# A change to a kernel

A Trainium2 kernel in Tile. Each change is traced through the code before it is run; then its result is given, and at the end why.

## The inputs

From the reference program:

~~~python
D_MODEL = 1024
BATCH = 1
SEQ = 256
DEPTH = 2
N_A_LAYERS = DEPTH // 2
N_B_LAYERS = DEPTH - N_A_LAYERS
D_FF = 2816
MACARON_WEIGHT = 0.5
D_RNN = D_MODEL
LRU_HEADS = 4
LRU_BLOCK = D_RNN // LRU_HEADS
CONV_WIDTH = 4
LRU_C = 8.0
N_HEADS = 8
HEAD_DIM = D_MODEL // N_HEADS
MOBA_BLOCK = 256
MOBA_TOPK = 3
Q_CHUNK = 16
N_BUCKETS = 32
MAX_DISTANCE = 128
RMS_EPS = 1e-6
kernel_name = "yoco_rglru_moba_macaron"
_drawn_inputs = setup_inputs
def setup_inputs(seed: int = 0) -> dict:
    key = jax.random.key(seed)
    ks = iter(jax.random.split(key, 64))
    def nrm(shape, scale):
        return jax.random.normal(next(ks), shape, jnp.float32) * scale
    def gain(shape):
        return 1.0 + nrm(shape, 0.05)
    d, f = D_MODEL, D_FF
    u = jax.random.uniform(next(ks), (N_A_LAYERS, D_RNN), jnp.float32, 0.9, 0.999)
    return {
        "x": nrm((BATCH, SEQ, d), 1.0),
        "ffn1_pre_g": gain((DEPTH, d)),
        "ffn1_post_g": gain((DEPTH, d)),
        "ffn1_w_gate": nrm((DEPTH, d, f), d ** -0.5),
        "ffn1_w_up": nrm((DEPTH, d, f), d ** -0.5),
        "ffn1_w_down": nrm((DEPTH, f, d), f ** -0.5),
        "ffn2_pre_g": gain((DEPTH, d)),
        "ffn2_post_g": gain((DEPTH, d)),
        "ffn2_w_gate": nrm((DEPTH, d, f), d ** -0.5),
        "ffn2_w_up": nrm((DEPTH, d, f), d ** -0.5),
        "ffn2_w_down": nrm((DEPTH, f, d), f ** -0.5),
        "mix_pre_g": gain((DEPTH, d)),
        "mix_post_g": gain((DEPTH, d)),
        "lru_w_in": nrm((N_A_LAYERS, d, 2 * D_RNN), d ** -0.5),
        "lru_b_in": nrm((N_A_LAYERS, 2 * D_RNN), 0.02),
        "lru_conv_w": nrm((N_A_LAYERS, CONV_WIDTH, D_RNN), CONV_WIDTH ** -0.5),
        "lru_conv_b": nrm((N_A_LAYERS, D_RNN), 0.02),
        "lru_w_r": nrm((N_A_LAYERS, LRU_HEADS, LRU_BLOCK, LRU_BLOCK), LRU_BLOCK ** -0.5),
        "lru_b_r": nrm((N_A_LAYERS, D_RNN), 0.02),
        "lru_w_i": nrm((N_A_LAYERS, LRU_HEADS, LRU_BLOCK, LRU_BLOCK), LRU_BLOCK ** -0.5),
        "lru_b_i": nrm((N_A_LAYERS, D_RNN), 0.02),
        "lru_lambda": jnp.log(u / (1.0 - u)),
        "lru_w_out": nrm((N_A_LAYERS, D_RNN, d), D_RNN ** -0.5),
        "lru_b_out": nrm((N_A_LAYERS, d), 0.02),
        "kv_norm_g": gain((d,)),
        "w_kv": nrm((d, 2 * N_HEADS * HEAD_DIM), d ** -0.5),
        "attn_w_q": nrm((N_B_LAYERS, d, N_HEADS * HEAD_DIM), d ** -0.5),
        "attn_w_o": nrm((N_B_LAYERS, N_HEADS * HEAD_DIM, d), (N_HEADS * HEAD_DIM) ** -0.5),
        "rel_bias": nrm((N_HEADS, N_BUCKETS), 0.5),
    }
def setup_inputs(seed=0):
    import zlib
    import numpy as np
    out = dict(_drawn_inputs(seed))
    spreads = {}
    factors = {'lru_b_r': 8.0, 'lru_b_i': 8.0}
    for name, (base, spread) in spreads.items():
        noise = np.random.default_rng([zlib.crc32(name.encode()), seed]).standard_normal(out[name].shape)
        drawn = base * np.exp(spread * noise) if base else spread * noise
        out[name] = __import__('jax').numpy.asarray(drawn.astype(out[name].dtype))
    for name, factor in factors.items():
        out[name] = (out[name] * factor).astype(out[name].dtype)
    return out
~~~

## The kernel

This version passes the check below.

~~~python
import math
from contextlib import ExitStack
import concourse.bass as bass
import concourse.tile as tile
from concourse import mybir
from concourse.masks import make_identity
from concourse._compat import with_exitstack
F32 = mybir.dt.float32
F32R = mybir.dt.float32r
BF16 = mybir.dt.bfloat16
AF = mybir.ActivationFunctionType
ALU = mybir.AluOpType
AX = mybir.AxisListType
P = 128
D = 1024
S = 256
NT = S // P
KD = D // P
FF = 2816
FC = 256
NFC = FF // FC
NH = 8
HD = 128
NB = 32
CW = 4
EPS = 1e-6
LRU_C = 8.0
WB = 512
NEG = -1.0e30
AHEAD = 4
WBUFS = 5
RBUFS = 3
KB1 = 12
KB2 = 8
class Prog:
    def __init__(self):
        self.steps = []
    def add(self, fn, *pieces):
        self.steps.append((fn, pieces))
    def run(self, prepare, ahead):
        order, seen = [], set()
        for _, pieces in self.steps:
            for p in pieces:
                if p not in seen:
                    seen.add(p)
                    order.append(p)
        at = {p: n for n, p in enumerate(order)}
        done = 0
        used = -1
        for fn, pieces in self.steps:
            for p in pieces:
                used = max(used, at[p])
            while done < len(order) and done <= used + ahead:
                prepare(order[done])
                done += 1
            fn()
@with_exitstack
def trunk_kernel(ctx, tc, t, out):
    nc = tc.nc
    cp = ctx.enter_context(tc.tile_pool(name="cp", bufs=1))
    wp = ctx.enter_context(tc.tile_pool(name="wp", bufs=WBUFS))
    ws = ctx.enter_context(tc.tile_pool(name="ws", bufs=2))
    ps = ctx.enter_context(tc.tile_pool(name="ps", bufs=2, space=bass.MemoryType.PSUM))
    prog = Prog()
    uid = [0]
    def nm(s):
        uid[0] += 1
        return f"{s}_{uid[0]}"
    def big(dtype=F32, shape=(P, D)):
        return ws.tile(list(shape), dtype, tag="big", name=nm("big"), bufs=11)
    def kb1(dtype=F32):
        return ws.tile([P, S], dtype, tag="kb1", name=nm("kb1"), bufs=KB1)
    def acc(tt):
        return ps.tile([P, D], F32, tag=f"acc{tt}", name=nm("acc"), bufs=1)
    def bank():
        return ps.tile([P, 512], F32, tag="bank", name=nm("bank"), bufs=2)
    def trb():
        return ps.tile([P, 512], F32, tag="trb", name=nm("trb"), bufs=2)
    def small(w=1):
        return ws.tile([P, w], F32, tag=f"small{w}", name=nm("small"), bufs=12)
    x0 = t["x"].rearrange("b s d -> (b s) d")
    x = []
    for tt in range(NT):
        xt = cp.tile([P, D], F32, tag=f"x{tt}", name=f"x{tt}")
        nc.sync.dma_start(xt, x0[tt * P:(tt + 1) * P, :])
        x.append(xt)
    ident = cp.tile([P, P], F32, tag="ident", name="ident")
    make_identity(nc, ident)
    mhalf = cp.tile([P, 1], F32, tag="mhalf", name="mhalf")
    nc.gpsimd.memset(mhalf, -0.5)
    rows = cp.tile([P, P], F32, tag="rows", name="rows")
    nc.vector.memset(rows, 0.0)
    lrow = cp.tile([P, P], F32, tag="lrow", name="lrow")
    nc.vector.memset(lrow, 0.0)
    col_of = {}
    at = 0
    for name, n in (("ffn1_pre_g", 16), ("mix_pre_g", 16), ("ffn2_pre_g", 16), ("kv_norm_g", 8),
                    ("lru_b_in", 16), ("lru_conv_w", 32), ("lru_conv_b", 8), ("lru_b_r", 8),
                    ("lru_b_i", 8)):
        a = t[name]
        if len(a.shape) == 1:
            src = a.rearrange("(k p) -> k p", p=P)
        elif len(a.shape) == 2:
            src = a.rearrange("l (k p) -> (l k) p", p=P)
        else:
            src = a.rearrange("l w (k p) -> (l w k) p", p=P)
        nc.scalar.dma_start(rows[at:at + n, :], src)
        col_of[name] = at
        at += n
    nc.scalar.dma_start(lrow[:KD, :], t["lru_lambda"].rearrange("l (k p) -> (l k) p", p=P))
    cols = cp.tile([P, 2, P], F32, tag="cols", name="cols")
    pc = trb()
    nc.tensor.transpose(pc[:, 0:P], rows, ident)
    nc.tensor.transpose(pc[:, P:2 * P], lrow, ident)
    nc.vector.tensor_copy(cols, pc[:, 0:2 * P].rearrange("p (a b) -> p a b", b=P))
    def col(name, i, n=1):
        c = col_of[name] + i
        return cols[:, 0, c:c + n]
    lam = cols[:, 1, 0:KD]
    sp = cp.tile([P, 6, KD], F32, tag="sp", name="sp")
    spp, spn = sp[:, 4, :], sp[:, 5, :]
    def lru_consts():
        e, z, z2, pl = sp[:, 0, :], sp[:, 1, :], sp[:, 2, :], sp[:, 3, :]
        nc.scalar.activation(e, lam, AF.Abs)
        nc.scalar.activation(e, e, AF.Exp, scale=-1.0)
        nc.vector.tensor_scalar(z, e, 2.0, None, op0=ALU.add)
        nc.vector.reciprocal(z, z)
        nc.vector.tensor_mul(z, e, z)
        nc.vector.tensor_mul(z2, z, z)
        nc.vector.memset(pl, 2.0 / 17.0)
        for c in (15, 13, 11, 9, 7, 5, 3, 1):
            nc.vector.tensor_mul(pl, pl, z2)
            nc.vector.tensor_scalar(pl, pl, 2.0 / c, None, op0=ALU.add)
        nc.vector.tensor_mul(pl, pl, z)
        nc.vector.tensor_scalar(z, lam, -1.0, 0.0, op0=ALU.mult, op1=ALU.max)
        nc.vector.tensor_add(pl, pl, z)
        nc.vector.tensor_scalar(spp, pl, LRU_C, None, op0=ALU.mult)
        nc.vector.tensor_scalar(spn, pl, -LRU_C, None, op0=ALU.mult)
    pieces = {}
    def prepare(key):
        kind = key[0]
        raw = wp.tile([P, 2048], F32, tag="raw", name=nm("raw"), bufs=RBUFS)
        if kind == "gu":
            _, gate, up, l, c, kh = key
            v = raw.rearrange("p (k g f) -> p k g f", k=4, g=2)
            for g, name in ((0, gate), (1, up)):
                src = t[name][l, kh * 512:(kh + 1) * 512, c * FC:(c + 1) * FC]
                nc.sync.dma_start(v[:, :, g, :], src.rearrange("(k p) f -> p k f", p=P))
        elif kind == "rows":
            _, name, l, k2 = key
            src = t[name][l, k2 * 256:(k2 + 1) * 256, :]
            nc.sync.dma_start(raw.rearrange("p (k f) -> p k f", k=2),
                              src.rearrange("(k p) f -> p k f", p=P))
        elif kind == "cols":
            _, name, l, c, kh = key
            a = t[name] if l is None else t[name][l]
            src = a[kh * 512:(kh + 1) * 512, c * WB:(c + 1) * WB]
            nc.sync.dma_start(raw.rearrange("p (k f) -> p k f", k=4),
                              src.rearrange("(k p) f -> p k f", p=P))
        else:
            _, name, l = key
            nc.sync.dma_start(raw.rearrange("p (k f) -> p k f", k=8),
                              t[name][l].rearrange("h (k p) j -> p (h k) j", p=P))
        hi = wp.tile([P, 2048], F32R, tag="whi", name=nm("whi"))
        lo = wp.tile([P, 2048], F32R, tag="wlo", name=nm("wlo"))
        nc.scalar.activation(hi, raw, AF.Copy)
        nc.vector.tensor_sub(lo, raw, hi.bitcast(F32))
        pieces[key] = (hi, lo)
    def mm3(o, a, b, start, stop):
        nc.tensor.matmul(o, a[0], b[0], start=start, stop=False)
        nc.tensor.matmul(o, a[0], b[1], start=False, stop=False)
        nc.tensor.matmul(o, a[1], b[0], start=False, stop=stop)
    def split(hi, lo, src):
        nc.scalar.activation(hi, src, AF.Copy)
        nc.vector.tensor_sub(lo, src, hi.bitcast(F32))
    def rstd_of(src, half):
        junk = ws.tile([P, D], BF16, tag="kb2", name=nm("junk"), bufs=KB2)
        ss, m, r = small(), small(), small()
        nc.scalar.activation(junk, src, AF.Square, accum_out=ss)
        f = 4.0 if half else 1.0
        nc.gpsimd.tensor_scalar(m, ss, f / D, f * EPS, op0=ALU.mult, op1=ALU.add)
        nc.gpsimd.tensor_tensor(r, m, mhalf, op=ALU.pow)
        return r
    def gain(name, l):
        g = ws.tile([P, D], F32, tag="gain", name=nm("gain"), bufs=2)
        a = t[name][l:l + 1, :]
        nc.sync.dma_start(g, a.broadcast_to([P, D]))
        return g
    def post(tt, src, g, half, split_out=None):
        r = rstd_of(src, half)
        for h in range(2):
            sl = slice(h * 512, (h + 1) * 512)
            y = ws.tile([P, 512], F32, tag="kb2", name=nm("y"), bufs=KB2)
            nc.vector.scalar_tensor_tensor(y, src[:, sl], r, g[:, sl], op0=ALU.mult, op1=ALU.mult)
            nc.vector.tensor_add(x[tt][:, sl], x[tt][:, sl], y)
            if split_out is not None:
                nc.sync.dma_start(split_out[:, sl], x[tt][:, sl])
    def pre(tt, name, i):
        hi, lo = big(F32R), big(F32R)
        for h in range(2):
            pt = trb()
            for k in range(4):
                kk = 4 * h + k
                nc.tensor.transpose(pt[:, k * P:(k + 1) * P], x[tt][:, kk * P:(kk + 1) * P], ident)
            xg = ws.tile([P, 512], F32, tag="kb2", name=nm("xg"), bufs=KB2)
            nc.vector.tensor_tensor(xg.rearrange("p (k s) -> p k s", k=4),
                                    pt.rearrange("p (k s) -> p k s", k=4),
                                    col(name, i * KD + 4 * h, 4).unsqueeze(2).to_broadcast([P, 4, P]),
                                    op=ALU.mult)
            sl = slice(h * 512, (h + 1) * 512)
            split(hi[:, sl], lo[:, sl], xg)
        r = rstd_of(x[tt], False)
        return (hi, lo), r
    def stat(a, k):
        return a[0][:, k * P:(k + 1) * P], a[1][:, k * P:(k + 1) * P]
    def ffn(which, l, pre_state, after):
        gate, up, down = (f"ffn{which}_w_{n}" for n in ("gate", "up", "down"))
        hT, psum_acc, gus, hid = {}, {}, {}, {}
        g = {}
        def load_gain():
            g[0] = gain(f"ffn{which}_post_g", l)
        prog.add(load_gain)
        def gu(c, tt):
            keys = [("gu", gate, up, l, c, kh) for kh in range(2)]
            def go():
                (xa, r) = pre_state[tt]
                b = bank()
                for kh in range(2):
                    w = pieces[keys[kh]]
                    wv = [a.rearrange("p (k f) -> p k f", k=4) for a in w]
                    for k in range(4):
                        mm3(b, stat(xa, 4 * kh + k), [a[:, k, :] for a in wv],
                            kh == 0 and k == 0, kh == 1 and k == 3)
                sl = ws.tile([P, FC], F32, tag="kb1", name=nm("sil"), bufs=KB1)
                hd = ws.tile([P, FC], F32, tag="kb1", name=nm("hid"), bufs=KB1)
                nc.scalar.activation(sl, b[:, 0:FC], AF.Silu, scale=r)
                nc.vector.scalar_tensor_tensor(hd, b[:, FC:], r, sl, op0=ALU.mult, op1=ALU.mult)
                hid[c, tt] = hd
            prog.add(go, *keys)
        def tr(c, tt):
            def go():
                pt = trb()
                hd = hid.pop((c, tt))
                for k in range(2):
                    nc.tensor.transpose(pt[:, k * P:(k + 1) * P], hd[:, k * P:(k + 1) * P], ident)
                hi = ws.tile([P, FC], F32R, tag="kb1", name=nm("hThi"), bufs=KB1)
                lo = ws.tile([P, FC], F32R, tag="kb1", name=nm("hTlo"), bufs=KB1)
                split(hi, lo, pt[:, 0:FC])
                hT[c, tt] = (hi, lo)
            prog.add(go)
        def dn(c, tt, ks=(0, 1)):
            key = ("rows", down, l, c)
            for k in ks:
                def go(k=k):
                    if c == 0 and k == 0:
                        psum_acc[tt] = acc(tt)
                    o = psum_acc[tt]
                    w = [a.rearrange("p (k f) -> p k f", k=2) for a in pieces[key]]
                    for h in range(2):
                        sl = slice(h * 512, (h + 1) * 512)
                        mm3(o[:, sl], stat(hT[c, tt], k), [a[:, k, sl] for a in w],
                            c == 0 and k == 0, c == NFC - 1 and k == 1)
                prog.add(go, key)
        L = NFC - 1
        order = [(0, 0), (1, 0), (0, 1), (1, 1)] + [(c, tt) for c in range(2, L) for tt in range(NT)]
        for n, u in enumerate(order):
            gu(*u)
            if n >= 1:
                tr(*order[n - 1])
            if n >= 2:
                dn(*order[n - 2])
        gu(L, 0)
        tr(L - 1, 1)
        dn(L - 1, 0, (0,))
        tr(L, 0)
        dn(L - 1, 0, (1,))
        dn(L, 0)
        prog.add(lambda: after(0, psum_acc[0], g[0]))
        gu(L, 1)
        dn(L - 1, 1, (0,))
        tr(L, 1)
        dn(L - 1, 1, (1,))
        dn(L, 1)
        prog.add(lambda: after(1, psum_acc[1], g[0]))
    def between(name, i, state, half=True):
        def after(tt, src, g):
            post(tt, src, g, half)
            state[tt] = pre(tt, name, i)
        return after
    def linear(name, l, c, tt, state, use):
        keys = [("cols", name, l, c, kh) for kh in range(2)]
        def go():
            xa, r = state[tt]
            b = bank()
            for kh in range(2):
                w = [a.rearrange("p (k f) -> p k f", k=4) for a in pieces[keys[kh]]]
                for k in range(4):
                    mm3(b, stat(xa, 4 * kh + k), [a[:, k, :] for a in w],
                        kh == 0 and k == 0, kh == 1 and k == 3)
            use(b, r)
        prog.add(go, *keys)
    def recurrent(l, state, after):
        st = {}
        def start():
            st["g"] = gain("mix_post_g", l)
            bo = ws.tile([P, D], F32, tag="gain", name=nm("bout"), bufs=2)
            nc.sync.dma_start(bo, t["lru_b_out"][l:l + 1, :].broadcast_to([P, D]))
            st["bo"] = bo
        prog.add(start)
        def proj(c, tt):
            def use(b, r):
                sb = ws.tile([P, WB], F32, tag="kb2", name=nm("psb"), bufs=KB2)
                nc.scalar.activation(sb, b, AF.Copy, scale=r)
                st["sb", c, tt] = sb
            linear("lru_w_in", l, c, tt, state, use)
        def turn(c):
            def go():
                st["pt", c] = []
                if c < 2:
                    xp = big(shape=(P, 4, S))
                    st["xp", c] = xp
                else:
                    st["ge", c] = big(shape=(P, 4, S))
                for b2 in range(2):
                    pt = trb().rearrange("p (c s) -> p c s", c=2)
                    for ci in range(2):
                        ct = 2 * b2 + ci
                        for tt in range(NT):
                            nc.tensor.transpose(pt[:, ci, tt * P:(tt + 1) * P],
                                                st["sb", c, tt][:, ct * P:(ct + 1) * P], ident)
                        bias = col("lru_b_in", 16 * l + 4 * c + ct)
                        if c < 2:
                            nc.scalar.activation(xp[:, ct, :], pt[:, ci, :], AF.Identity, bias=bias)
                        else:
                            nc.scalar.activation(st["ge", c][:, ct, :], pt[:, ci, :], AF.Gelu_apprx_tanh,
                                                 bias=bias)
            prog.add(go)
        def conv(c):
            def go():
                xp = st["xp", c]
                cv = big(shape=(P, 4, S))
                hi, lo = big(F32R, (P, 4, S)), big(F32R, (P, 4, S))
                for ct in range(4):
                    k = 4 * c + ct
                    wcol = [col("lru_conv_w", (l * CW + w) * KD + k) for w in range(CW)]
                    nc.scalar.activation(cv[:, ct, :], xp[:, ct, :], AF.Identity, scale=wcol[3],
                                         bias=col("lru_conv_b", l * KD + k))
                    for w in (2, 1, 0):
                        back = CW - 1 - w
                        nc.vector.scalar_tensor_tensor(cv[:, ct, back:], xp[:, ct, 0:S - back], wcol[w],
                                                       cv[:, ct, back:], op0=ALU.mult, op1=ALU.add)
                split(hi, lo, cv)
                st["cv", c], st["cvs", c] = cv, (hi, lo)
            prog.add(go)
        def gates(c):
            kr, ki = ("heads", "lru_w_r", l), ("heads", "lru_w_i", l)
            def go():
                rr, ii = big(shape=(P, 4, S)), big(shape=(P, 4, S))
                hi, lo = st["cvs", c]
                for hh in range(2):
                    h = 2 * c + hh
                    for jt in range(2):
                        b = bank().rearrange("p (g s) -> p g s", g=2)
                        for gi, key in ((0, kr), (1, ki)):
                            w = [a.rearrange("p (k f) -> p k f", k=8) for a in pieces[key]]
                            for kt in range(2):
                                mm3(b[:, gi, :], [a[:, 2 * h + kt, jt * P:(jt + 1) * P] for a in w],
                                    (hi[:, 2 * hh + kt, :], lo[:, 2 * hh + kt, :]), kt == 0, kt == 1)
                        ct = 2 * hh + jt
                        k = l * KD + 4 * c + ct
                        nc.scalar.activation(rr[:, ct, :], b[:, 0, :], AF.Sigmoid, bias=col("lru_b_r", k))
                        nc.scalar.activation(ii[:, ct, :], b[:, 1, :], AF.Sigmoid, bias=col("lru_b_i", k))
                st["r", c], st["i", c] = rr, ii
            prog.add(go, kr, ki)
        def scan(c):
            def go():
                rr, ii, cv = st["r", c], st["i", c], st["cv", c]
                th, a, u = big(shape=(P, 4, S)), big(shape=(P, 4, S)), ii
                nc.vector.tensor_mul(u, ii, cv)
                for ct in range(4):
                    k = 4 * c + ct
                    nc.scalar.activation(th[:, ct, :], rr[:, ct, :], AF.Tanh, scale=spp[:, k:k + 1])
                for ct in range(4):
                    k = 4 * c + ct
                    nc.scalar.activation(a[:, ct, :], rr[:, ct, :], AF.Exp, scale=spn[:, k:k + 1])
                a2 = rr
                nc.scalar.activation(a2, a, AF.Square)
                nc.vector.scalar_tensor_tensor(th, a2, 1.0, th, op0=ALU.add, op1=ALU.mult)
                nc.scalar.activation(th, th, AF.Sqrt)
                nc.vector.tensor_mul(u, u, th)
                h = cv
                for ct in range(4):
                    nc.vector.tensor_tensor_scan(h[:, ct, :], a[:, ct, :], u[:, ct, :], 0.0,
                                                 op0=ALU.mult, op1=ALU.add)
                st["h", c] = h
            prog.add(go)
        def gated(c):
            def go():
                h = st["h", c]
                hi, lo = big(F32R, (P, 4, S)), big(F32R, (P, 4, S))
                nc.vector.tensor_mul(h, h, st["ge", 2 + c])
                split(hi, lo, h)
                st["hs", c] = (hi, lo)
            prog.add(go)
        def o_proj(k, tt):
            key = ("rows", "lru_w_out", l, k // 2)
            def go():
                if k == 0:
                    st["acc", tt] = acc(tt)
                o = st["acc", tt]
                hi, lo = st["hs", k // 4]
                a = (hi[:, k % 4, tt * P:(tt + 1) * P], lo[:, k % 4, tt * P:(tt + 1) * P])
                w = [b.rearrange("p (k f) -> p k f", k=2) for b in pieces[key]]
                for h in range(2):
                    sl = slice(h * 512, (h + 1) * 512)
                    mm3(o[:, sl], a, [b[:, k % 2, sl] for b in w], k == 0, k == KD - 1)
            prog.add(go, key)
        def fin(tt):
            def go():
                m = big()
                nc.vector.tensor_add(m, st["acc", tt], st["bo"])
                after(tt, m, st["g"])
            prog.add(go)
        proj(0, 0)
        proj(0, 1)
        turn(0)
        proj(1, 0)
        conv(0)
        proj(1, 1)
        gates(0)
        turn(1)
        scan(0)
        proj(2, 0)
        conv(1)
        proj(2, 1)
        gates(1)
        turn(2)
        scan(1)
        proj(3, 0)
        gated(0)
        proj(3, 1)
        for k in range(2):
            for tt in range(NT):
                o_proj(k, tt)
        turn(3)
        for k in range(2, 4):
            for tt in range(NT):
                o_proj(k, tt)
        gated(1)
        for tt in range(NT):
            for k in range(4, 8):
                o_proj(k, tt)
            fin(tt)
    kvt = {}
    def shared_kv(state):
        def proj(c, tt):
            def use(b, r):
                if c < 2:
                    sb = ws.tile([P, WB], F32, tag="kb2", name=nm("psb"), bufs=KB2)
                    nc.scalar.activation(sb, b, AF.Copy, scale=r)
                    kvt["sb", c, tt] = sb
                else:
                    if (c, tt) == (2, 0):
                        kvt["v"] = [big() for _ in range(NT)]
                    sl = slice((c - 2) * WB, (c - 1) * WB)
                    nc.scalar.activation(kvt["v"][tt][:, sl], b, AF.Copy, scale=r)
            linear("w_kv", None, c, tt, state, use)
        def turn(c):
            def go():
                kt = big(shape=(P, 4, S))
                for b2 in range(2):
                    pt = trb().rearrange("p (c s) -> p c s", c=2)
                    for ci in range(2):
                        ct = 2 * b2 + ci
                        for tt in range(NT):
                            nc.tensor.transpose(pt[:, ci, tt * P:(tt + 1) * P],
                                                kvt["sb", c, tt][:, ct * P:(ct + 1) * P], ident)
                    nc.vector.tensor_copy(kt[:, 2 * b2:2 * b2 + 2, :], pt)
                kvt["k", c] = kt
            prog.add(go)
        proj(0, 0)
        proj(1, 0)
        proj(0, 1)
        proj(1, 1)
        turn(0)
        proj(2, 0)
        turn(1)
        proj(2, 1)
        proj(3, 0)
        proj(3, 1)
    tb = cp.tile([P, NH, S], F32, tag="tb", name="tb")
    def bias_tables():
        Y = 512
        oh = big(shape=(P, Y))
        nc.scalar.dma_start(oh[:NB, 0:Y], t["onehot"])
        rb = small(8)
        nc.scalar.dma_start(rb[:NB, 0:NH], t["rel_bias"].rearrange("h b -> b h"))
        b = bank()
        nc.tensor.matmul(b[:NH, :], rb[:NB, 0:NH], oh[:NB, 0:Y], start=True, stop=True)
        rr = big(shape=(P, Y))
        nc.vector.memset(rr[:NH, S:], NEG)
        nc.vector.tensor_copy(rr[:NH, 0:S], b[:NH, 0:S])
        dp = ctx.enter_context(tc.tile_pool(name="dp", bufs=1, space=bass.MemoryType.DRAM))
        scratch = dp.tile([NH, P, Y], F32, tag="skew", name="skew")
        nc.scalar.dma_start(scratch, rr[:NH, 0:Y].unsqueeze(1).to_broadcast([NH, P, Y]))
        src = bass.AP(tensor=scratch.tensor, offset=scratch.offset + 127,
                      ap=[[Y - 1, P], [P * Y, NH], [1, S]])
        nc.scalar.dma_start(tb, src)
    def attention(j, l, state, after):
        st = {}
        scale = HD ** -0.5
        def start():
            st["g"] = gain("mix_post_g", l)
        prog.add(start)
        def proj(c, tt):
            def use(b, r):
                sb = ws.tile([P, WB], F32, tag="kb2", name=nm("psb"), bufs=KB2)
                nc.scalar.activation(sb, b, AF.Copy, scale=r)
                st["sb", c, tt] = sb
            linear("attn_w_q", j, c, tt, state, use)
        def turn(c, b2):
            def go():
                pt = trb().rearrange("p (c s) -> p c s", c=2)
                for ci in range(2):
                    ct = 2 * b2 + ci
                    for tt in range(NT):
                        nc.tensor.transpose(pt[:, ci, tt * P:(tt + 1) * P],
                                            st["sb", c, tt][:, ct * P:(ct + 1) * P], ident)
                hi = ws.tile([P, 2, S], F32R, tag="kb2", name=nm("qhi"), bufs=KB2)
                lo = ws.tile([P, 2, S], F32R, tag="kb2", name=nm("qlo"), bufs=KB2)
                split(hi, lo, pt)
                st["q", 4 * c + 2 * b2] = (hi[:, 0, :], lo[:, 0, :])
                st["q", 4 * c + 2 * b2 + 1] = (hi[:, 1, :], lo[:, 1, :])
            prog.add(go)
        def scores(h, ti):
            def go():
                w = (ti + 1) * P
                b = bank()
                q = [a[:, ti * P:(ti + 1) * P] for a in st["q", h]]
                if ti == 0:
                    st["k", h] = kb1(F32R), kb1(F32R)
                    split(*st["k", h], kvt["k", h // 4][:, h % 4, :])
                kk = [a[:, 0:w] for a in st["k", h]]
                mm3(b[:, 0:w], q, kk, True, True)
                s = ws.tile([P, S], F32, tag="kb1", name=nm("s"), bufs=KB1)
                nc.vector.scalar_tensor_tensor(s[:, 0:w], b[:, 0:w], scale, tb[:, h, S - w:],
                                               op0=ALU.mult, op1=ALU.add)
                mx, sm, ri = small(), small(), small()
                nc.vector.tensor_reduce(mx, s[:, 0:w], axis=AX.X, op=ALU.max, negate=True)
                nc.scalar.activation(s[:, 0:w], s[:, 0:w], AF.Exp, bias=mx, accum_out=sm)
                nc.vector.reciprocal(ri, sm)
                nc.vector.tensor_scalar(s[:, 0:w], s[:, 0:w], ri, None, op0=ALU.mult)
                st["p", h, ti] = s
            prog.add(go)
        def mix(h):
            def go():
                pt = trb()
                p0, p1 = st["p", h, 0], st["p", h, 1]
                nc.tensor.transpose(pt[:, 0:P], p0[:, 0:P], ident)
                nc.tensor.transpose(pt[:, P:2 * P], p1[:, 0:P], ident)
                nc.tensor.transpose(pt[:, 2 * P:3 * P], p1[:, P:2 * P], ident)
                hi = ws.tile([P, 3 * P], F32R, tag="kb2", name=nm("pThi"), bufs=KB2)
                lo = ws.tile([P, 3 * P], F32R, tag="kb2", name=nm("pTlo"), bufs=KB2)
                split(hi, lo, pt[:, 0:3 * P])
                b = bank()
                vs = kb1(F32R), kb1(F32R)
                for jt in range(2):
                    sl = slice(jt * HD, (jt + 1) * HD)
                    split(vs[0][:, sl], vs[1][:, sl], kvt["v"][jt][:, h * HD:(h + 1) * HD])
                v = [[a[:, jt * HD:(jt + 1) * HD] for a in vs] for jt in range(2)]
                mm3(b[:, 0:S], v[0], (hi[:, 0:S], lo[:, 0:S]), True, False)
                mm3(b[:, P:S], v[1], (hi[:, S:], lo[:, S:]), False, True)
                oh = ws.tile([P, S], F32R, tag="kb1", name=nm("ohi"), bufs=KB1)
                ol = ws.tile([P, S], F32R, tag="kb1", name=nm("olo"), bufs=KB1)
                split(oh, ol, b[:, 0:S])
                st["o", h] = (oh, ol)
            prog.add(go)
        def o_proj(h, tt):
            key = ("rows", "attn_w_o", j, h // 2)
            def go():
                if h == 0:
                    st["acc", tt] = acc(tt)
                o = st["acc", tt]
                a = [b[:, tt * P:(tt + 1) * P] for b in st["o", h]]
                w = [b.rearrange("p (k f) -> p k f", k=2) for b in pieces[key]]
                for hf in range(2):
                    sl = slice(hf * 512, (hf + 1) * 512)
                    mm3(o[:, sl], a, [b[:, h % 2, sl] for b in w], h == 0, h == NH - 1)
            prog.add(go, key)
        proj(0, 0)
        proj(0, 1)
        turn(0, 0)
        turn(0, 1)
        proj(1, 0)
        for h in (0, 1):
            scores(h, 0)
            scores(h, 1)
        proj(1, 1)
        mix(0)
        mix(1)
        turn(1, 0)
        turn(1, 1)
        for h in range(2, 8):
            scores(h, 0)
            scores(h, 1)
            for tt in range(NT):
                o_proj(h - 2, tt)
            mix(h)
        for tt in range(NT):
            o_proj(6, tt)
            o_proj(7, tt)
            prog.add(lambda tt=tt: after(tt, st["acc", tt], st["g"]))
    s1 = {}
    def begin():
        for tt in range(NT):
            s1[tt] = pre(tt, "ffn1_pre_g", 0)
        lru_consts()
        bias_tables()
    prog.add(begin)
    s2, s3, s4, s5, s6, s7 = ({} for _ in range(6))
    ffn(1, 0, s1, between("mix_pre_g", 0, s2))
    recurrent(0, s2, between("ffn2_pre_g", 0, s3, half=False))
    ffn(2, 0, s3, between("kv_norm_g", 0, s4))
    shared_kv(s4)
    prog.add(lambda: s5.update({tt: pre(tt, "ffn1_pre_g", 1) for tt in range(NT)}))
    ffn(1, 1, s5, between("mix_pre_g", 1, s6))
    attention(0, 1, s6, between("ffn2_pre_g", 1, s7, half=False))
    def last(tt, src, g):
        post(tt, src, g, True, out.rearrange("b s d -> (b s) d")[tt * P:(tt + 1) * P, :])
    ffn(2, 1, s7, last)
    prog.run(prepare, AHEAD)
_INS = ["x", "ffn1_pre_g", "ffn1_post_g", "ffn1_w_gate", "ffn1_w_up", "ffn1_w_down",
        "ffn2_pre_g", "ffn2_post_g", "ffn2_w_gate", "ffn2_w_up", "ffn2_w_down",
        "mix_pre_g", "mix_post_g", "lru_w_in", "lru_b_in", "lru_conv_w", "lru_conv_b",
        "lru_w_r", "lru_b_r", "lru_w_i", "lru_b_i", "lru_lambda", "lru_w_out", "lru_b_out",
        "kv_norm_g", "w_kv", "attn_w_q", "attn_w_o", "rel_bias"]
_OUTS = [((1, S, D), "float32")]
def _onehot():
    import numpy as np
    n = np.maximum(255 - np.arange(512), 0)
    exact = NB // 2
    nf = np.maximum(n, 1).astype(np.float32)
    large = exact + (np.log(nf / np.float32(exact)) / np.float32(math.log(128 / exact))
                     * np.float32(NB - exact)).astype(np.int32)
    bucket = np.where(n < exact, n, np.minimum(large, NB - 1))
    return (np.arange(NB)[:, None] == bucket[None, :]).astype(np.float32)
def kernel(**inputs):
    import numpy as _np
    import concourse.bacc as _bacc
    import concourse.tile as _tile
    from concourse import mybir as _mybir
    from concourse.bass_utils import run_bass_kernel_spmd as _run
    nc = _bacc.Bacc("TRN2", target_bir_lowering=False, num_devices=1)
    arrays, args = {}, {}
    given = {name: inputs[name] for name in _INS}
    given["onehot"] = _onehot()
    for name, a in given.items():
        a = _np.ascontiguousarray(a)
        arrays[f"in_{name}_dram"] = a
        args[name] = nc.dram_tensor(f"in_{name}_dram", a.shape, _mybir.dt.from_np(a.dtype),
                                    kind="ExternalInput").ap()
    outs = []
    for i, (shape, dtype) in enumerate(_OUTS):
        dt = _mybir.dt.from_np(_np.dtype(dtype))
        outs.append(nc.dram_tensor(f"out_{i}_dram", shape, dt, kind="ExternalOutput").ap())
    with _tile.TileContext(nc) as tc:
        trunk_kernel(tc, args, *outs)
    r = _run(nc, [arrays], core_ids=[0])
    got = tuple(r.results[0][f"out_{i}_dram"] for i in range(len(_OUTS)))
    return got[0]
~~~

## The check

Each version is built for the chip and then run in the instruction-level simulator with its race detector on. The run must end, and the outputs must be finite and agree with the reference within bounds. A version can fail by a data race, a semaphore race, a deadlock, NaN or inf, wrong values, a read of memory that it has not written, or a refusal by the build. The simulator fills memory that was never written with NaN and refuses most reads of bytes that still belong to an earlier tile. Tile gives a tile its slot at its first write; tiles of one tag take their slots in the order in which the code first writes them, while other ready work may be reordered; a deadlock over slots is found when the kernel is built.

## Change 1, to the kernel above

~~~diff
--- before.py
+++ after.py
@@ -29,9 +29,11 @@
 NEG = -1.0e30
 AHEAD = 4
 WBUFS = 5
-RBUFS = 3
+RBUFS = 5
+SPLIT = 512
+BIGS = 14
 KB1 = 12
-KB2 = 8
+KB2 = 6
 class Prog:
     def __init__(self):
         self.steps = []
@@ -67,7 +69,7 @@
         uid[0] += 1
         return f"{s}_{uid[0]}"
     def big(dtype=F32, shape=(P, D)):
-        return ws.tile(list(shape), dtype, tag="big", name=nm("big"), bufs=11)
+        return ws.tile(list(shape), dtype, tag="big", name=nm("big"), bufs=BIGS)
     def kb1(dtype=F32):
         return ws.tile([P, S], dtype, tag="kb1", name=nm("kb1"), bufs=KB1)
     def acc(tt):
@@ -88,38 +90,34 @@
     make_identity(nc, ident)
     mhalf = cp.tile([P, 1], F32, tag="mhalf", name="mhalf")
     nc.gpsimd.memset(mhalf, -0.5)
-    rows = cp.tile([P, P], F32, tag="rows", name="rows")
-    nc.vector.memset(rows, 0.0)
-    lrow = cp.tile([P, P], F32, tag="lrow", name="lrow")
-    nc.vector.memset(lrow, 0.0)
     col_of = {}
-    at = 0
-    for name, n in (("ffn1_pre_g", 16), ("mix_pre_g", 16), ("ffn2_pre_g", 16), ("kv_norm_g", 8),
-                    ("lru_b_in", 16), ("lru_conv_w", 32), ("lru_conv_b", 8), ("lru_b_r", 8),
-                    ("lru_b_i", 8)):
-        a = t[name]
-        if len(a.shape) == 1:
-            src = a.rearrange("(k p) -> k p", p=P)
-        elif len(a.shape) == 2:
-            src = a.rearrange("l (k p) -> (l k) p", p=P)
-        else:
-            src = a.rearrange("l w (k p) -> (l w k) p", p=P)
-        nc.scalar.dma_start(rows[at:at + n, :], src)
-        col_of[name] = at
-        at += n
-    nc.scalar.dma_start(lrow[:KD, :], t["lru_lambda"].rearrange("l (k p) -> (l k) p", p=P))
-    cols = cp.tile([P, 2, P], F32, tag="cols", name="cols")
-    pc = trb()
-    nc.tensor.transpose(pc[:, 0:P], rows, ident)
-    nc.tensor.transpose(pc[:, P:2 * P], lrow, ident)
-    nc.vector.tensor_copy(cols, pc[:, 0:2 * P].rearrange("p (a b) -> p a b", b=P))
+    cols = {}
+    def load_rows(tag, names):
+        rows = cp.tile([P, P], F32, tag="rows", name=nm("rows"))
+        nc.vector.memset(rows, 0.0)
+        at = 0
+        for name, n in names:
+            a = t[name]
+            if len(a.shape) == 1:
+                src = a.rearrange("(k p) -> k p", p=P)
+            elif len(a.shape) == 2:
+                src = a.rearrange("l (k p) -> (l k) p", p=P)
+            else:
+                src = a.rearrange("l w (k p) -> (l w k) p", p=P)
+            nc.scalar.dma_start(rows[at:at + n, :], src)
+            col_of[name] = (tag, at)
+            at += n
+        cols[tag] = cp.tile([P, P], F32, tag=f"cols{tag}", name=nm("cols"))
+        pc = trb()
+        nc.tensor.transpose(pc[:, 0:P], rows, ident)
+        nc.vector.tensor_copy(cols[tag], pc[:, 0:P])
     def col(name, i, n=1):
-        c = col_of[name] + i
-        return cols[:, 0, c:c + n]
-    lam = cols[:, 1, 0:KD]
+        tag, c = col_of[name]
+        return cols[tag][:, c + i:c + i + n]
     sp = cp.tile([P, 6, KD], F32, tag="sp", name="sp")
     spp, spn = sp[:, 4, :], sp[:, 5, :]
     def lru_consts():
+        lam = col("lru_lambda", 0, KD)
         e, z, z2, pl = sp[:, 0, :], sp[:, 1, :], sp[:, 2, :], sp[:, 3, :]
         nc.scalar.activation(e, lam, AF.Abs)
         nc.scalar.activation(e, e, AF.Exp, scale=-1.0)
@@ -134,37 +132,43 @@
         nc.vector.tensor_mul(pl, pl, z)
         nc.vector.tensor_scalar(z, lam, -1.0, 0.0, op0=ALU.mult, op1=ALU.max)
         nc.vector.tensor_add(pl, pl, z)
-        nc.vector.tensor_scalar(spp, pl, LRU_C, None, op0=ALU.mult)
+        nc.vector.tensor_scalar(spp, pl, LRU_C / 2, None, op0=ALU.mult)
         nc.vector.tensor_scalar(spn, pl, -LRU_C, None, op0=ALU.mult)
     pieces = {}
     def prepare(key):
         kind = key[0]
-        raw = wp.tile([P, 2048], F32, tag="raw", name=nm("raw"), bufs=RBUFS)
-        if kind == "gu":
-            _, gate, up, l, c, kh = key
-            v = raw.rearrange("p (k g f) -> p k g f", k=4, g=2)
-            for g, name in ((0, gate), (1, up)):
-                src = t[name][l, kh * 512:(kh + 1) * 512, c * FC:(c + 1) * FC]
-                nc.sync.dma_start(v[:, :, g, :], src.rearrange("(k p) f -> p k f", p=P))
-        elif kind == "rows":
-            _, name, l, k2 = key
-            src = t[name][l, k2 * 256:(k2 + 1) * 256, :]
-            nc.sync.dma_start(raw.rearrange("p (k f) -> p k f", k=2),
-                              src.rearrange("(k p) f -> p k f", p=P))
-        elif kind == "cols":
-            _, name, l, c, kh = key
-            a = t[name] if l is None else t[name][l]
-            src = a[kh * 512:(kh + 1) * 512, c * WB:(c + 1) * WB]
-            nc.sync.dma_start(raw.rearrange("p (k f) -> p k f", k=4),
-                              src.rearrange("(k p) f -> p k f", p=P))
-        else:
-            _, name, l = key
-            nc.sync.dma_start(raw.rearrange("p (k f) -> p k f", k=8),
-                              t[name][l].rearrange("h (k p) j -> p (h k) j", p=P))
         hi = wp.tile([P, 2048], F32R, tag="whi", name=nm("whi"))
         lo = wp.tile([P, 2048], F32R, tag="wlo", name=nm("wlo"))
-        nc.scalar.activation(hi, raw, AF.Copy)
-        nc.vector.tensor_sub(lo, raw, hi.bitcast(F32))
+        for half in range(2):
+            raw = wp.tile([P, 1024], F32, tag="raw", name=nm("raw"), bufs=RBUFS)
+            if kind == "gu":
+                _, gate, up, l, c, kh = key
+                src = t[up if half else gate][l, kh * 512:(kh + 1) * 512, c * FC:(c + 1) * FC]
+                src = src.rearrange("(k p) f -> p k f", p=P)
+                sub, n = [a.rearrange("p (k g f) -> p k g f", k=4, g=2)[:, :, half, :] for a in (hi, lo)], 4
+            else:
+                sub = [a[:, half * 1024:(half + 1) * 1024] for a in (hi, lo)]
+                if kind == "rows":
+                    _, name, l, k2 = key
+                    k = 2 * k2 + half
+                    src, n = t[name][l, k * P:(k + 1) * P, :].rearrange("p (k f) -> p k f", k=4), 4
+                elif kind == "cols":
+                    _, name, l, c, kh = key
+                    a = t[name] if l is None else t[name][l]
+                    k = 4 * kh + 2 * half
+                    src = a[k * P:(k + 2) * P, c * WB:(c + 1) * WB].rearrange("(k p) f -> p k f", p=P)
+                    n = 2
+                else:
+                    _, name, l = key
+                    src = t[name][l, 2 * half:2 * half + 2].rearrange("h (k p) j -> p (h k) j", p=P)
+                    n = 4
+                sub = [a.rearrange("p (k f) -> p k f", k=n) for a in sub]
+            rv = raw.rearrange("p (k f) -> p k f", k=n)
+            nc.sync.dma_start(rv, src)
+            for q in range(0, n, n // 2):
+                sl = slice(q, q + n // 2)
+                nc.scalar.activation(sub[0][:, sl, :], rv[:, sl, :], AF.Copy)
+                nc.vector.tensor_sub(sub[1][:, sl, :], rv[:, sl, :], sub[0][:, sl, :].bitcast(F32))
         pieces[key] = (hi, lo)
     def mm3(o, a, b, start, stop):
         nc.tensor.matmul(o, a[0], b[0], start=start, stop=False)
@@ -213,7 +217,7 @@
         return (hi, lo), r
     def stat(a, k):
         return a[0][:, k * P:(k + 1) * P], a[1][:, k * P:(k + 1) * P]
-    def ffn(which, l, pre_state, after):
+    def ffn(which, l, pre_state, after, middle=None):
         gate, up, down = (f"ffn{which}_w_{n}" for n in ("gate", "up", "down"))
         hT, psum_acc, gus, hid = {}, {}, {}, {}
         g = {}
@@ -264,6 +268,8 @@
         L = NFC - 1
         order = [(0, 0), (1, 0), (0, 1), (1, 1)] + [(c, tt) for c in range(2, L) for tt in range(NT)]
         for n, u in enumerate(order):
+            if n == 6 and middle is not None:
+                prog.add(middle)
             gu(*u)
             if n >= 1:
                 tr(*order[n - 1])
@@ -375,22 +381,23 @@
         def scan(c):
             def go():
                 rr, ii, cv = st["r", c], st["i", c], st["cv", c]
-                th, a, u = big(shape=(P, 4, S)), big(shape=(P, 4, S)), ii
+                s, q, u = big(shape=(P, 4, S)), big(shape=(P, 4, S)), ii
                 nc.vector.tensor_mul(u, ii, cv)
                 for ct in range(4):
                     k = 4 * c + ct
-                    nc.scalar.activation(th[:, ct, :], rr[:, ct, :], AF.Tanh, scale=spp[:, k:k + 1])
+                    nc.scalar.activation(s[:, ct, :], rr[:, ct, :], AF.Sigmoid, scale=spn[:, k:k + 1])
                 for ct in range(4):
                     k = 4 * c + ct
-                    nc.scalar.activation(a[:, ct, :], rr[:, ct, :], AF.Exp, scale=spn[:, k:k + 1])
-                a2 = rr
-                nc.scalar.activation(a2, a, AF.Square)
-                nc.vector.scalar_tensor_tensor(th, a2, 1.0, th, op0=ALU.add, op1=ALU.mult)
-                nc.scalar.activation(th, th, AF.Sqrt)
-                nc.vector.tensor_mul(u, u, th)
+                    nc.scalar.activation(rr[:, ct, :], rr[:, ct, :], AF.Tanh, scale=spp[:, k:k + 1])
+                nc.vector.tensor_scalar(q, s, -1.0, 1.0, op0=ALU.mult, op1=ALU.add)
+                nc.vector.reciprocal(q, q)
+                nc.vector.tensor_mul(u, u, q)
+                nc.vector.tensor_mul(s, s, q)
+                nc.scalar.activation(rr, rr, AF.Sqrt)
+                nc.vector.tensor_mul(u, u, rr)
                 h = cv
                 for ct in range(4):
-                    nc.vector.tensor_tensor_scan(h[:, ct, :], a[:, ct, :], u[:, ct, :], 0.0,
+                    nc.vector.tensor_tensor_scan(h[:, ct, :], s[:, ct, :], u[:, ct, :], 0.0,
                                                  op0=ALU.mult, op1=ALU.add)
                 st["h", c] = h
             prog.add(go)
@@ -422,28 +429,25 @@
                 after(tt, m, st["g"])
             prog.add(go)
         proj(0, 0)
+        proj(1, 0)
         proj(0, 1)
         turn(0)
-        proj(1, 0)
         conv(0)
         proj(1, 1)
+        turn(1)
         gates(0)
-        turn(1)
+        conv(1)
+        proj(2, 0)
         scan(0)
-        proj(2, 0)
-        conv(1)
+        gates(1)
         proj(2, 1)
-        gates(1)
+        scan(1)
         turn(2)
-        scan(1)
         proj(3, 0)
+        proj(3, 1)
         gated(0)
-        proj(3, 1)
-        for k in range(2):
-            for tt in range(NT):
-                o_proj(k, tt)
         turn(3)
-        for k in range(2, 4):
+        for k in range(4):
             for tt in range(NT):
                 o_proj(k, tt)
         gated(1)
@@ -460,10 +464,9 @@
                     nc.scalar.activation(sb, b, AF.Copy, scale=r)
                     kvt["sb", c, tt] = sb
                 else:
-                    if (c, tt) == (2, 0):
-                        kvt["v"] = [big() for _ in range(NT)]
-                    sl = slice((c - 2) * WB, (c - 1) * WB)
-                    nc.scalar.activation(kvt["v"][tt][:, sl], b, AF.Copy, scale=r)
+                    if tt == 0:
+                        kvt["v", c - 2] = big(shape=(P, NT, WB))
+                    nc.scalar.activation(kvt["v", c - 2][:, tt, :], b, AF.Copy, scale=r)
             linear("w_kv", None, c, tt, state, use)
         def turn(c):
             def go():
@@ -478,17 +481,8 @@
                     nc.vector.tensor_copy(kt[:, 2 * b2:2 * b2 + 2, :], pt)
                 kvt["k", c] = kt
             prog.add(go)
-        proj(0, 0)
-        proj(1, 0)
-        proj(0, 1)
-        proj(1, 1)
-        turn(0)
-        proj(2, 0)
-        turn(1)
-        proj(2, 1)
-        proj(3, 0)
-        proj(3, 1)
-    tb = cp.tile([P, NH, S], F32, tag="tb", name="tb")
+        return proj, turn
+    tb = []
     def bias_tables():
         Y = 512
         oh = big(shape=(P, Y))
@@ -503,10 +497,12 @@
         dp = ctx.enter_context(tc.tile_pool(name="dp", bufs=1, space=bass.MemoryType.DRAM))
         scratch = dp.tile([NH, P, Y], F32, tag="skew", name="skew")
         nc.scalar.dma_start(scratch, rr[:NH, 0:Y].unsqueeze(1).to_broadcast([NH, P, Y]))
-        src = bass.AP(tensor=scratch.tensor, offset=scratch.offset + 127,
-                      ap=[[Y - 1, P], [P * Y, NH], [1, S]])
-        nc.scalar.dma_start(tb, src)
-    def attention(j, l, state, after):
+        for q in range(2):
+            src = bass.AP(tensor=scratch.tensor, offset=scratch.offset + 127 + 4 * q * P * Y,
+                          ap=[[Y - 1, P], [P * Y, 4], [1, S]])
+            tb.append(big(shape=(P, 4, S)))
+            nc.scalar.dma_start(tb[q], src)
+    def attention(j, l, state, kv_state, after):
         st = {}
         scale = HD ** -0.5
         def start():
@@ -520,14 +516,15 @@
             linear("attn_w_q", j, c, tt, state, use)
         def turn(c, b2):
             def go():
+                if b2 == 0:
+                    st["qs", c] = big(F32R, (P, 4, S)), big(F32R, (P, 4, S))
                 pt = trb().rearrange("p (c s) -> p c s", c=2)
                 for ci in range(2):
                     ct = 2 * b2 + ci
                     for tt in range(NT):
                         nc.tensor.transpose(pt[:, ci, tt * P:(tt + 1) * P],
                                             st["sb", c, tt][:, ct * P:(ct + 1) * P], ident)
-                hi = ws.tile([P, 2, S], F32R, tag="kb2", name=nm("qhi"), bufs=KB2)
-                lo = ws.tile([P, 2, S], F32R, tag="kb2", name=nm("qlo"), bufs=KB2)
+                hi, lo = [a[:, 2 * b2:2 * b2 + 2, :] for a in st["qs", c]]
                 split(hi, lo, pt)
                 st["q", 4 * c + 2 * b2] = (hi[:, 0, :], lo[:, 0, :])
                 st["q", 4 * c + 2 * b2 + 1] = (hi[:, 1, :], lo[:, 1, :])
@@ -543,7 +540,7 @@
                 kk = [a[:, 0:w] for a in st["k", h]]
                 mm3(b[:, 0:w], q, kk, True, True)
                 s = ws.tile([P, S], F32, tag="kb1", name=nm("s"), bufs=KB1)
-                nc.vector.scalar_tensor_tensor(s[:, 0:w], b[:, 0:w], scale, tb[:, h, S - w:],
+                nc.vector.scalar_tensor_tensor(s[:, 0:w], b[:, 0:w], scale, tb[h // 4][:, h % 4, S - w:],
                                                op0=ALU.mult, op1=ALU.add)
                 mx, sm, ri = small(), small(), small()
                 nc.vector.tensor_reduce(mx, s[:, 0:w], axis=AX.X, op=ALU.max, negate=True)
@@ -566,14 +563,14 @@
                 vs = kb1(F32R), kb1(F32R)
                 for jt in range(2):
                     sl = slice(jt * HD, (jt + 1) * HD)
-                    split(vs[0][:, sl], vs[1][:, sl], kvt["v"][jt][:, h * HD:(h + 1) * HD])
+                    split(vs[0][:, sl], vs[1][:, sl], kvt["v", h // 4][:, jt, h % 4 * HD:(h % 4 + 1) * HD])
                 v = [[a[:, jt * HD:(jt + 1) * HD] for a in vs] for jt in range(2)]
                 mm3(b[:, 0:S], v[0], (hi[:, 0:S], lo[:, 0:S]), True, False)
                 mm3(b[:, P:S], v[1], (hi[:, S:], lo[:, S:]), False, True)
-                oh = ws.tile([P, S], F32R, tag="kb1", name=nm("ohi"), bufs=KB1)
-                ol = ws.tile([P, S], F32R, tag="kb1", name=nm("olo"), bufs=KB1)
-                split(oh, ol, b[:, 0:S])
-                st["o", h] = (oh, ol)
+                if h % 4 == 0:
+                    st["os", h // 4] = big(F32R, (P, 4, S)), big(F32R, (P, 4, S))
+                st["o", h] = [a[:, h % 4, :] for a in st["os", h // 4]]
+                split(*st["o", h], b[:, 0:S])
             prog.add(go)
         def o_proj(h, tt):
             key = ("rows", "attn_w_o", j, h // 2)
@@ -587,44 +584,71 @@
                     sl = slice(hf * 512, (hf + 1) * 512)
                     mm3(o[:, sl], a, [b[:, h % 2, sl] for b in w], h == 0, h == NH - 1)
             prog.add(go, key)
+        kv_proj, kv_turn = shared_kv(kv_state)
+        def kv(c):
+            kv_proj(c, 0)
+            kv_proj(c, 1)
+            if c < 2:
+                kv_turn(c)
+        def both_scores(h):
+            scores(h, 0)
+            scores(h, 1)
+        kv(0)
+        kv(2)
         proj(0, 0)
         proj(0, 1)
         turn(0, 0)
         turn(0, 1)
+        both_scores(0)
+        both_scores(1)
         proj(1, 0)
-        for h in (0, 1):
+        proj(1, 1)
+        turn(1, 0)
+        turn(1, 1)
+        both_scores(2)
+        both_scores(3)
+        kv_proj(1, 0)
+        mix(0)
+        kv_proj(1, 1)
+        mix(1)
+        kv_turn(1)
+        kv_proj(3, 0)
+        mix(2)
+        kv_proj(3, 1)
+        for h in range(4, 8):
             scores(h, 0)
             scores(h, 1)
-        proj(1, 1)
-        mix(0)
-        mix(1)
-        turn(1, 0)
-        turn(1, 1)
-        for h in range(2, 8):
-            scores(h, 0)
-            scores(h, 1)
-            for tt in range(NT):
-                o_proj(h - 2, tt)
-            mix(h)
-        for tt in range(NT):
-            o_proj(6, tt)
-            o_proj(7, tt)
-            prog.add(lambda tt=tt: after(tt, st["acc", tt], st["g"]))
-    s1 = {}
+            o_proj(h - 4, 0)
+            o_proj(h - 4, 1)
+            mix(h - 1)
+        o_proj(4, 0)
+        mix(7)
+        for h in range(5, 8):
+            o_proj(h, 0)
+        prog.add(lambda: after(0, st["acc", 0], st["g"]))
+        for h in range(4, 8):
+            o_proj(h, 1)
+        prog.add(lambda: after(1, st["acc", 1], st["g"]))
+    s1, s2, s3, s4, s5, s6, s7 = ({} for _ in range(7))
     def begin():
+        load_rows("first", (("ffn1_pre_g", 16),))
         for tt in range(NT):
             s1[tt] = pre(tt, "ffn1_pre_g", 0)
+    begin()
+    def later():
+        load_rows("rest", (("mix_pre_g", 16), ("ffn2_pre_g", 16), ("kv_norm_g", 8), ("lru_b_in", 16),
+                           ("lru_conv_w", 32), ("lru_conv_b", 8), ("lru_b_r", 8), ("lru_b_i", 8),
+                           ("lru_lambda", 8)))
         lru_consts()
-        bias_tables()
-    prog.add(begin)
-    s2, s3, s4, s5, s6, s7 = ({} for _ in range(6))
-    ffn(1, 0, s1, between("mix_pre_g", 0, s2))
+    def both(tt, src, g):
+        post(tt, src, g, True)
+        s5[tt] = pre(tt, "ffn1_pre_g", 1)
+        s4[tt] = pre(tt, "kv_norm_g", 0)
+    ffn(1, 0, s1, between("mix_pre_g", 0, s2), later)
     recurrent(0, s2, between("ffn2_pre_g", 0, s3, half=False))
-    ffn(2, 0, s3, between("kv_norm_g", 0, s4))
-    shared_kv(s4)
-    prog.add(lambda: s5.update({tt: pre(tt, "ffn1_pre_g", 1) for tt in range(NT)}))
-    ffn(1, 1, s5, between("mix_pre_g", 1, s6))
-    attention(0, 1, s6, between("ffn2_pre_g", 1, s7, half=False))
+    ffn(2, 0, s3, both)
+    ffn(1, 1, s5, between("mix_pre_g", 1, s6), bias_tables)
+    attention(0, 1, s6, s4, between("ffn2_pre_g", 1, s7, half=False))
     def last(tt, src, g):
         post(tt, src, g, True, out.rearrange("b s d -> (b s) d")[tt * P:(tt + 1) * P, :])
     ffn(2, 1, s7, last)
~~~

### Trace

1. Hunks in order.
 - Constants: raw becomes 5 slots of half size, `big` goes 11 to 14, `kb2` goes 8 to 6.
 - Parameter rows: `load_rows` is called twice, with tag `rows` shared and `colsfirst`/`colsrest`; `col` indexes by tag; `lam` moves.
 - `spp` is halved; `prepare` works in two halves of 1024 columns, four copies per piece.
 - `ffn` gains `middle`; `scan` has new algebra; the recurrent step order changes.
 - `kvt["v", c]` is `[P, NT, WB]`; `shared_kv` returns functions; `tb` becomes two `big` tiles.
 - Attention puts q and o in `big` tiles and has a new schedule; `begin()` runs directly; `both` makes s5 and s4.

2. SBUF per partition. cp: x 8192, ident 512, mhalf 32, rows 512, cols 1024, sp 192, about 10464. wp: 5*8192*2 + 5*4096 = 102400. ws: 57344 + 12288 + 12288 + 8192 + about 768 = 90880. The sum is about 203.7 thousand bytes. The Trainium skill gives about 208 KiB (212992) usable, so over 9000 bytes stay free; the old version used about 208350. PSUM tags are unchanged: 4 + 2 + 2 banks.

3. Rows. The first call fills 16 rows; the second fills 16+16+8+16+32+8+8+8+8 = 120, under 128. `nc.vector.memset(rows, 0.0)` covers all bytes before each transpose. Can the second memset hit live data? The only slot of tag `rows` is released by the first transpose, coded earlier. `col("mix_pre_g")` is first read in `after(0)`, at the end of the first ffn, while `later` is added at n == 6. `ffn1_pre_g` holds both layers in "first". `lru_lambda` is 2-D and gives 8 rows, so `lam` has 8 columns.

4. `prepare` layouts.
 - gu: half 0 is gate into `[:, :, 0, :]`, half 1 is up into `[:, :, 1, :]`; source `[P,4,256]` and `rv` have the same shape.
 - rows: k = 2*k2+half fills columns half*1024 onward, the layout `dn` and `o_proj` read as k.
 - cols: k = 4*kh + 2*half, two blocks of 512, giving local blocks 2*half and 2*half+1.
 - heads: heads 2*half and 2*half+1, two 128-row blocks each, giving index 2h+kt as `gates` reads.
 The loop `range(0, n, n // 2)` gives q = 0,2 for n=4 and 0,1 for n=2, so every byte of hi and lo is written. Raw slots free once copied and depend only on whi/wlo, whose slots depend on matmuls: no circle there.

5. Weight slots: five, so it is enough that a piece sees its last use before a step needs an index five higher.
 - Recurrent: proj(0) 0,1; proj(1) 2,3; proj(0,1) reads 0,1 at maximum 3; gates(0) 4,5; proj(2,0) 6,7; gates(1) reads 4,5 at maximum 7; proj(3) 8,9; outputs 10 to 13, with 12 and 13 read again for tt=1 at maximum 13.
 - Attention: kv0 0,1; kv2 2,3; q0 4,5; q1 6,7; kv1 8,9; kv3 10,11; w_o 12 to 15; o_proj(4,1) reads 14 at maximum 15.
 No distance reaches five.

6. `scan` algebra, with y = 8*pl*r and a = exp(-y). `s` = sigmoid(-y) = a/(1+a). `q` = 1/(1-s) = 1+a. `s*q` = a. `spp` now gives y/2, and tanh(y/2) = (1-a)/(1+a). Then q*sqrt(tanh(y/2)) = sqrt((1+a)(1-a)), the same multiplier as the old sqrt((1+a²)tanh y). Is `rr` overwritten too early? Sigmoid reads all four `ct` first, then Tanh works in place. Since 1-s is at least 0.5 and tanh is not negative, no infinity or NaN arises.

7. `big` through the recurrent layer: s2 holds 4. turn(0) and conv(0) bring it to 8, then 7 as xp0 ends. turn(1) 8; gates(0) 10, then 8; conv(1) 11, then 10; scan(0) adds s and q, 12, then 8; gates(1) 10; scan(1) 10. The peak of 12 fits 14.

8. `big` later. `both` keeps s5 (4) and s4 (4). `bias_tables` adds oh, rr and two tb: 12 at most, then 10. s5 ends as s6 arrives: s6 4, s4 4, tb 2 = 10. kv(0) adds kt0 (11); kv(2) adds v0 (12); turn(0,0) adds qs0 (14). That is exactly full. Does the next allocation wait on something behind it? It is qs1 in turn(1,0), after `proj(1, 1)`, the last reader of s6; those matmuls need only weights, s6, banks and `kb2`. That leaves 10, then 12.
 After both_scores(3), qs0 and kt0 end: 9. mix(0) takes os0 (11), kv_turn(1) kt1 (12), kv_proj(3,0) v1 (13), then s4 ends. mix(4) and s7 have room.

9. Other tags.
 - `kb1`: four heads of scores before any mix hold 8 probability tiles; with two k tiles 10, and mix(0) needs two more after k is dead. 12 slots suffice.
 - `kb2`: kv_proj(1,0), mix(0), kv_proj(1,1), mix(1) write 1+2+1+2 = 6, and mix(0)'s pair is released by its own matmuls.
 - `small1`: four lasting r values (s4, s6) leave eight for three-tile groups.

10. Attention indices. kt0 exists before scores 0 to 3, kt1 and v1 before scores(4) and mix(4). mix(3) runs at h=4, mix(6) at h=7, then mix(7). o_proj(h-4) at h=7 reads o3; o_proj(4,0) reads o4 from h=5; o_proj(5..7,0) follow mix(7). Each accumulator sees h from 0 to 7 in order, with start at 0 and stop at 7. `kvt["v", h // 4][:, jt, h % 4 * HD:...]` matches the write `[:, tt, :]`.

11. Bias reads: the offset adds 4*q*P*Y = 262144*q; within a head the furthest element is 127 + 127*511 + 255 = 65279, under 65536, so no read leaves its head. Element (p, i) is row p, column 127-p+i, as before. `tb[h // 4][:, h % 4, S - w:]` picks the same head.

12. s4 and its r are computed in `both` after `post` and before the layer-1 ffn alters x, the same x as the old order. `s5` is likewise complete before its ffn.

13. No fault was found. The riskiest new access is qs0 in the fourteenth `big` slot, closed by `proj(1, 1)` releasing s6 before `turn(1, 0)` asks for more. The remaining doubt is in builder acceptance of the partial index `t[name][l, 2 * half:2 * half + 2]` and tight slot scheduling. The forecast is a pass.

Verdict before the run: it passes the check (chance of passing: 83 in 100).

### Result

The version passed the check.

## Why change 1 passed

A near version deadlocked:

~~~text
DeadlockException: Deadlock detected!
Tile big_1170_6349 (needed by I-6356, InstTensorTensor from kernel.py::179) is waiting for a slot of tag 'big' of pool 'ws' (bufs=15); all of that tag's slots are held by big_1082_5865, big_1083_5866, big_1104_5965, big_1105_5966, big_1127_6076, big_1142_6171, big_1154_6237, big_1155_6238, big_1169_6348, big_767_4219, big_768_4220, big_799_4346, big_800_4347, big_881_4759, big_882_4761.
Tile whi_1213_6468 (needed by I-6472, InstActivation from kernel.py::170) is waiting for a slot of tag 'whi' of pool 'wp' (bufs=5); all of that tag's slots are held by whi_1145_6184, whi_1149_6198, whi_1157_6266, whi_1161_6280, whi_1209_6454.
[cut]
~~~

From that version to this one:

~~~diff
--- before.py
+++ after.py
@@ -32,5 +32,5 @@
 RBUFS = 5
 SPLIT = 512
-BIGS = 15
+BIGS = 14
 KB1 = 12
 KB2 = 6
@@ -465,8 +465,7 @@
                     kvt["sb", c, tt] = sb
                 else:
-                    if (c, tt) == (2, 0):
-                        kvt["v"] = [big() for _ in range(NT)]
-                    sl = slice((c - 2) * WB, (c - 1) * WB)
-                    nc.scalar.activation(kvt["v"][tt][:, sl], b, AF.Copy, scale=r)
+                    if tt == 0:
+                        kvt["v", c - 2] = big(shape=(P, NT, WB))
+                    nc.scalar.activation(kvt["v", c - 2][:, tt, :], b, AF.Copy, scale=r)
             linear("w_kv", None, c, tt, state, use)
         def turn(c):
@@ -565,5 +564,5 @@
                 for jt in range(2):
                     sl = slice(jt * HD, (jt + 1) * HD)
-                    split(vs[0][:, sl], vs[1][:, sl], kvt["v"][jt][:, h * HD:(h + 1) * HD])
+                    split(vs[0][:, sl], vs[1][:, sl], kvt["v", h // 4][:, jt, h % 4 * HD:(h % 4 + 1) * HD])
                 v = [[a[:, jt * HD:(jt + 1) * HD] for a in vs] for jt in range(2)]
                 mm3(b[:, 0:S], v[0], (hi[:, 0:S], lo[:, 0:S]), True, False)
@@ -587,28 +586,34 @@
             prog.add(go, key)
         kv_proj, kv_turn = shared_kv(kv_state)
-        for c in range(2):
+        def kv(c):
             kv_proj(c, 0)
             kv_proj(c, 1)
-            kv_turn(c)
-        kv_proj(2, 0)
-        kv_proj(2, 1)
+            if c < 2:
+                kv_turn(c)
+        def both_scores(h):
+            scores(h, 0)
+            scores(h, 1)
+        kv(0)
+        kv(2)
         proj(0, 0)
         proj(0, 1)
         turn(0, 0)
         turn(0, 1)
-        for h in range(3):
-            scores(h, 0)
-            scores(h, 1)
+        both_scores(0)
+        both_scores(1)
         proj(1, 0)
         proj(1, 1)
-        kv_proj(3, 0)
-        mix(0)
-        scores(3, 0)
-        scores(3, 1)
-        mix(1)
-        kv_proj(3, 1)
         turn(1, 0)
         turn(1, 1)
+        both_scores(2)
+        both_scores(3)
+        kv_proj(1, 0)
+        mix(0)
+        kv_proj(1, 1)
+        mix(1)
+        kv_turn(1)
+        kv_proj(3, 0)
         mix(2)
+        kv_proj(3, 1)
         for h in range(4, 8):
             scores(h, 0)
~~~

The easiest place to break is tag `big` at the first query `turn`. With `BIGS = 14`, the live tiles are four for `s4`, two for `tb`, four for `s6`, one `kt`, one `kvt["v", 0]` and the `qs` pair: 14, exactly full. What keeps it right is `kv(0)` then `kv(2)`, with `kv_proj(1, ...)` moved later, together with `kvt["v", c - 2] = big(shape=(P, NT, WB))`, one value tile at a time.

The near version had run `kv_turn` for both c and allocated both `kvt["v"]` tiles: 16 against bufs=15. Its message lists 15 holders; counting names, big_1169 is the first `qs` tile and big_1170 the second, needed by I-6356. The `s6` tiles could leave only after `proj(1, 0)` (the first pair) and `proj(1, 1)` (the second), both coded after `scores`, whose banks come earlier in tag order and which need `qs`. The stuck whi_1213 agrees: by the name count, whi_1145 and whi_1149 are the pieces of `proj(1, ...)`, still unread.

Tiles of one tag are first written in code order, as the check's text says, and a slot frees only after the last access to its tile. In the passing version `turn(1, 0)` follows `proj(1, 1)`, so the next pair finds the `s6` slots.

The trace in hindsight. The forecast was right. Step 8 decided it: it found the exactly full 14 at `turn(0,0)` and the release by `proj(1, 1)`.

One count in step 8 is false: "qs0 and kt0 end: 9". `tb[0]` also ends there, because heads 4 to 7 read `tb[1]`, so 8 stay: four of `s4`, `tb[1]`, `v0` and the `qs1` pair. The following 11, 12 and 13 are therefore 10, 11 and 12. The error is on the safe side.

Step 13's two doubts, the index `t[name][l, 2 * half:2 * half + 2]` and the tight slots, are settled for the build and simulator. Chip behaviour is not run.

To carry over. When tiles move into a shared tag or projections are reordered, list the tiles alive at each allocation and check that the reader which frees the next slot is coded before that allocation, or needs nothing that follows it.
